# A change to a kernel

A Trainium2 kernel in Tile for eight cores. Each change is traced through the code before it is run; then its result is given, and at the end why.

## The inputs

From the reference program:

~~~python
D_MODEL = 1024
BATCH = 1
SEQ = 2048
DEPTH = 1
N_MIXERS = 2
POOL_EXPAND = 2
D_POOL = POOL_EXPAND * D_MODEL
POOL_WINDOWS = (2, 4, 8, 16)
N_POOL_GROUPS = len(POOL_WINDOWS)
POOL_GROUP = D_POOL // N_POOL_GROUPS
HEAD_DIM = 64
N_HEADS = D_MODEL // HEAD_DIM
N_KV = 4
HPG = N_HEADS // N_KV
D_ATT = N_HEADS * HEAD_DIM
D_KV = N_KV * HEAD_DIM
N_BRANCH = 3
CMP_BLOCK = 32
CMP_STRIDE = 16
CMP_HIDDEN = 4 * HEAD_DIM
SEL_BLOCK = 64
SEL_TOPN = 8
WINDOW = 256
Q_BLOCK = 64
NSA_SPLITS = (D_ATT, D_KV, D_KV, D_KV, D_KV, D_KV, D_KV, D_ATT, N_BRANCH * N_HEADS)
NSA_VALUE_SLOTS = (2, 4, 6)
D_NSA_IN = sum(NSA_SPLITS)
N_POOL_LAYERS = (DEPTH + N_MIXERS - 1) // N_MIXERS
N_NSA_LAYERS = DEPTH // N_MIXERS
DN_ALPHA = (2.0 * DEPTH) ** 0.25
DN_BETA = (8.0 * DEPTH) ** -0.25
LN_EPS = 1e-5
NEG_INF = -1e30
FORCE_SCORE = 1e9
kernel_name = 'hybrid_pool_nsa_deepnorm'
_drawn_inputs = setup_float32
def setup_float32(seed: int = 0) -> dict:
    key = jax.random.key(0)
    k = jax.random.split(key, 16)
    nA, nB = N_POOL_LAYERS, N_NSA_LAYERS
    def nrm(kk, shape, scale):
        return jax.random.normal(kk, shape, jnp.float32) * scale
    pool_col = jnp.asarray(np.concatenate([np.full(D_POOL, DN_BETA), np.ones(D_POOL)]), dtype=jnp.float32)
    nsa_col = jnp.asarray(np.concatenate([np.full(n, DN_BETA if s in NSA_VALUE_SLOTS else 1.0)
                                          for s, n in enumerate(NSA_SPLITS)]), dtype=jnp.float32)
    return {
        'x': nrm(k[0], (BATCH, SEQ, D_MODEL), 1.0),
        'ln_g': 1.0 + nrm(k[1], (DEPTH, D_MODEL), 0.02),
        'ln_b': nrm(k[2], (DEPTH, D_MODEL), 0.02),
        'pool_w_in': nrm(k[3], (nA, D_MODEL, 2 * D_POOL), D_MODEL ** -0.5) * pool_col,
        'pool_w_grp': nrm(k[4], (nA, N_POOL_GROUPS, POOL_GROUP, POOL_GROUP), POOL_GROUP ** -0.5),
        'pool_scale': 1.0 + nrm(k[5], (nA, D_POOL), 0.02),
        'pool_w_out': nrm(k[6], (nA, D_POOL, D_MODEL), D_POOL ** -0.5 * DN_BETA),
        'nsa_w_in': nrm(k[7], (nB, D_MODEL, D_NSA_IN), D_MODEL ** -0.5) * nsa_col,
        'nsa_cmp_pos_k': nrm(k[8], (nB, CMP_BLOCK, HEAD_DIM), 0.02),
        'nsa_cmp_w1_k': nrm(k[9], (nB, CMP_BLOCK * HEAD_DIM, CMP_HIDDEN), (CMP_BLOCK * HEAD_DIM) ** -0.5),
        'nsa_cmp_w2_k': nrm(k[10], (nB, CMP_HIDDEN, HEAD_DIM), CMP_HIDDEN ** -0.5),
        'nsa_cmp_pos_v': nrm(k[11], (nB, CMP_BLOCK, HEAD_DIM), 0.02),
        'nsa_cmp_w1_v': nrm(k[12], (nB, CMP_BLOCK * HEAD_DIM, CMP_HIDDEN), (CMP_BLOCK * HEAD_DIM) ** -0.5),
        'nsa_cmp_w2_v': nrm(k[13], (nB, CMP_HIDDEN, HEAD_DIM), CMP_HIDDEN ** -0.5),
        'nsa_w_out': nrm(k[14], (nB, D_ATT, D_MODEL), D_ATT ** -0.5 * DN_BETA),
    }
def setup_float32(seed=0):
    import zlib
    import numpy as np
    out = dict(_drawn_inputs(seed))
    spreads = {}
    factors = {'ln_b': 2.781, 'pool_scale': 8.0}
    for name, (base, spread) in spreads.items():
        noise = np.random.default_rng([zlib.crc32(name.encode()), seed]).standard_normal(out[name].shape)
        drawn = base * np.exp(spread * noise) if base else spread * noise
        out[name] = __import__('jax').numpy.asarray(drawn.astype(out[name].dtype))
    for name, factor in factors.items():
        out[name] = (out[name] * factor).astype(out[name].dtype)
    return out
def setup_inputs():
    return {k: jnp.asarray(v).astype(jnp.bfloat16) for k, v in setup_float32(0).items()}
~~~

## The kernel

This version passes the check below.

~~~python
import numpy as np
import concourse.bass as bass
from concourse import mybir
from concourse.libnrt import PhysicalAddress, get_dma_mask_from_physical
from concourse.masks import make_identity
from concourse.replica_groups import logical_to_physical_core_id
BF = mybir.dt.bfloat16
F32 = mybir.dt.float32
ALU = mybir.AluOpType
AF = mybir.ActivationFunctionType
ET = mybir.EngineType
S, D, DP, NG = 2048, 1024, 2048, 4
WINS = (2, 4, 8, 16)
ALPHA = 2.0 ** 0.25 * 1.0
EPS = 1e-5
GROUPS = [list(range(8))]
def input_shard_spec():
    return {"pool_w_grp": (None, ("core_a", "core_b"), None, None)}
def core_table():
    t = np.zeros((8, 72), np.float32)
    for r in range(8):
        t[r, 0] = 0.0 if r == 0 else 1.0
        t[r, 1] = 1.0 / WINS[r // 2]
        for g, w in enumerate(WINS):
            for j in range(16):
                t[r, 8 + g * 16 + j] = w / min(r * 256 + j + 1, w)
    return t
def rank0_of(arm):
    base = arm.logical - arm.logical % 8
    return base
def kernel(tc, ins, outs):
    nc = tc.nc
    x, win, wgrp = ins["x"], ins["pool_w_in"], ins["pool_w_grp"]
    wout, scale_in = ins["pool_w_out"], ins["pool_scale"]
    ln_g, ln_b = ins["ln_g"], ins["ln_b"]
    out = outs[0]
    alpha = 2.0 ** 0.25
    table = nc.inline_tensor(core_table(), name="core_table")
    with tc.sbuf_pool(name="const", bufs=1) as cp, tc.psum_pool(name="acc", bufs=4) as ps, tc.psum_pool(
        name="yps", bufs=1
    ) as yps:
        ident = cp.tile([128, 128], BF, name="ident")
        make_identity(nc, ident[:])
        epsT = cp.tile([128, 1], F32, name="epsT")
        nc.vector.memset(epsT[:], EPS)
        tab = cp.tile([128, 72], F32, name="tab")
        xn = cp.tile([128, 2, D], BF, name="xn")
        xh = cp.tile([16, D], BF, name="xh")
        xT = cp.tile([128, 8, 272], BF, name="xT")
        xp = cp.tile([128, NG, 8, 256], BF, name="xp")
        sz = cp.tile([128, 16, 256], BF, name="sz")
        gT = cp.tile([128, 16, 256], BF, name="gT")
        wo = cp.tile([128, 16, D], BF, name="wo")
        gB = cp.tile([128, D], BF, name="gB")
        bB = cp.tile([128, D], BF, name="bB")
        scn = cp.tile([16, 128], BF, name="scn")
        scT = cp.tile([128, 16], F32, name="scT")
        wcm = cp.tile([128, 4, 512], BF, name="wcm")
        wca = cp.tile([128, 8, 4 * 512], BF, name="wca")
        r32 = cp.tile([128, D], F32, name="r32")
        yb = cp.tile([128, 2, D], BF, name="yb")
        st = cp.tile([128, 2, 2, 6], F32, name="st")
        mv = cp.tile([128, 2, 2], F32, name="mv")
        rs = cp.tile([128, 2, 2], F32, name="rs")
        pid = nc.sync.partition_id()
        pida = nc.scalar.partition_id()
        with tc.sbuf_pool(name="early", bufs=1) as ep:
            wz = ep.tile([128, 4, 8, 512], BF, name="wz")
            wu = ep.tile([128, 4, 512], BF, name="wu")
            wuT = ep.tile([128, 4, 4, 128], BF, name="wuT")
            wg = ep.tile([128, 4, 512], BF, name="wg")
            sA = ep.tile([128, 8, 272], BF, name="sA")
            sB = ep.tile([128, 8, 272], BF, name="sB")
            xw = ep.tile([128, 8, 272], BF, name="xw")
            kh, grp = pid % 2, pid // 2
            nc.sync.dma_start(
                out=wu[:],
                in_=win[0, bass.ds(kh * 512, 512), bass.ds(grp * 512, 512)].rearrange("(a p) c -> p a c", p=128),
            )
            nc.scalar.dma_start(
                out=xn[:], in_=x[0, bass.ds(pida * 256, 256), :].rearrange("(a p) c -> p a c", p=128)
            )
            nc.sync.dma_start(out=wg[:], in_=wgrp[0, 0].rearrange("(a p) c -> p a c", p=128))
            nc.scalar.dma_start(out=xh[:], in_=x[0, bass.ds(((pida + 7) % 8) * 256 + 240, 16), :])
            nc.scalar.dma_start(out=tab[:], in_=table[bass.ds(pida, 1), :].broadcast_to([128, 72]))
            for b in range(4):
                nc.sync.dma_start(
                    out=wz[:, b],
                    in_=win[0, :, DP + b * 512 : DP + (b + 1) * 512].rearrange("(a p) c -> p a c", p=128),
                )
            nc.gpsimd.dma_start(out=scn[:], in_=scale_in[0].rearrange("(a p) -> a p", p=128))
            nc.gpsimd.dma_start(out=gB[:], in_=ln_g[0:1, :].broadcast_to([128, D]))
            nc.gpsimd.dma_start(out=bB[:], in_=ln_b[0:1, :].broadcast_to([128, D]))
            for a in range(4):
                pt = ps.tile([128, 4, 128], BF, name="pt", tag="acc")
                for c in range(4):
                    nc.tensor.transpose(pt[:, c], wu[:, a, c * 128 : (c + 1) * 128], ident[:])
                nc.vector.tensor_copy(wuT[:, :, a, :], pt[:])
            for tt in range(2):
                for h in range(2):
                    pt = ps.tile([128, 4, 128], BF, name="ptx", tag="acc")
                    for c in range(4):
                        k = h * 4 + c
                        nc.tensor.transpose(pt[:, c], xn[:, tt, k * 128 : (k + 1) * 128], ident[:])
                    nc.scalar.copy(xT[:, h * 4 : h * 4 + 4, 16 + tt * 128 : 16 + (tt + 1) * 128], pt[:])
            pth = ps.tile([128, 8, 16], BF, name="pth", tag="acc")
            for k in range(8):
                nc.tensor.transpose(pth[:, k], xh[:, k * 128 : (k + 1) * 128], ident[:16, :16])
            nc.vector.tensor_scalar(
                out=xT[:, :, 0:16], in0=pth[:], scalar1=tab[:, 0:1], scalar2=None, op0=ALU.mult
            )
            psc = ps.tile([128, 16], BF, name="psc", tag="acc")
            nc.tensor.transpose(psc[:], scn[:], ident[:16, :16])
            nc.vector.tensor_copy(scT[:], psc[:])
            for a in range(4):
                pw = ps.tile([128, 512], F32, name="pw", tag="acc")
                for c in range(4):
                    nc.tensor.matmul(pw[:], wuT[:, c, a, :], wg[:, c, :], start=(c == 0), stop=(c == 3))
                nc.scalar.activation(wcm[:, a, :], pw[:], AF.Copy, scale=tab[:, 1:2])
            with tc.collective(replica_groups=GROUPS, shared_outs=[wca[:]], sems=1) as cc:
                inc = cc.remote_dma_broadcast_einops(
                    wca[:], wcm[:].rearrange("p a c -> p (a c)"), remote_sem=cc.sems[0], repeat="R p f -> S p R f"
                )
                cc.wait_inc(cc.sems[0], inc, acquire=[wca[:]])
            for q in range(4):
                nc.sync.dma_start(
                    out=wo[:, q * 4 : q * 4 + 4],
                    in_=wout[0, q * 512 : (q + 1) * 512, :].rearrange("(a p) c -> p a c", p=128),
                )
            for c2 in range(8):
                pz = ps.tile([128, 2, 256], F32, name="pz", tag="acc")
                for i in range(2):
                    c = c2 * 2 + i
                    for k in range(8):
                        nc.tensor.matmul(
                            pz[:, i],
                            wz[:, c // 4, k, (c % 4) * 128 : (c % 4 + 1) * 128],
                            xT[:, k, 16:272],
                            start=(k == 0),
                            stop=(k == 7),
                        )
                nc.scalar.activation(sz[:, c2 * 2 : c2 * 2 + 2], pz[:], AF.Silu)
            prev, lo = xT, 0
            for g, w in enumerate(WINS):
                cur = sA if g % 2 == 0 else sB
                hw = w // 2
                nlo = lo + hw
                nc.vector.tensor_tensor(
                    out=cur[:, :, nlo:272], in0=prev[:, :, nlo:272], in1=prev[:, :, nlo - hw : 272 - hw], op=ALU.add
                )
                nc.vector.tensor_scalar(
                    out=xw[:, :, 16:272], in0=xT[:, :, 16:272], scalar1=float(w), scalar2=None, op0=ALU.mult
                )
                nc.vector.tensor_tensor(
                    out=xp[:, g, :, 16:256], in0=cur[:, :, 32:272], in1=xw[:, :, 32:272], op=ALU.subtract
                )
                fix = cp.tile([128, 8, 16], F32, name="fix", bufs=2)
                nc.vector.tensor_tensor(
                    out=fix[:],
                    in0=cur[:, :, 16:32],
                    in1=tab[:, 8 + g * 16 : 24 + g * 16].unsqueeze(1).broadcast_to([128, 8, 16]),
                    op=ALU.mult,
                )
                nc.vector.tensor_tensor(
                    out=xp[:, g, :, 0:16], in0=fix[:], in1=xw[:, :, 16:32], op=ALU.subtract
                )
                prev, lo = cur, nlo
        with tc.sbuf_pool(name="late", bufs=1) as lp:
            rbuf = [lp.tile([128, 8, D], BF, name=f"rbuf{t}") for t in range(2)]
            for c2 in range(8):
                pm = ps.tile([128, 2, 256], F32, name="pm", tag="acc")
                for i in range(2):
                    c = c2 * 2 + i
                    g, dc = c // 4, c % 4
                    for k in range(8):
                        off = (k % 4) * 512 + dc * 128
                        nc.tensor.matmul(
                            pm[:, i],
                            wca[:, 2 * g + k // 4, off : off + 128],
                            xp[:, g, k, :],
                            start=(k == 0),
                            stop=(k == 7),
                        )
                for i in range(2):
                    c = c2 * 2 + i
                    nc.vector.scalar_tensor_tensor(
                        out=gT[:, c],
                        in0=pm[:, i],
                        scalar=scT[:, c : c + 1],
                        in1=sz[:, c],
                        op0=ALU.mult,
                        op1=ALU.mult,
                    )
            with tc.collective(replica_groups=GROUPS, shared_outs=[rbuf[0][:], rbuf[1][:]], sems=2) as cc:
                for tt in range(2):
                    for h in range(2):
                        py = yps.tile([128, 512], F32, name=f"py{tt}{h}")
                        sl = slice(h * 512, (h + 1) * 512)
                        for c in range(16):
                            nc.tensor.matmul(
                                py[:],
                                gT[:, c, tt * 128 : (tt + 1) * 128],
                                wo[:, c, sl],
                                start=(c == 0),
                                stop=(c == 15),
                            )
                        nc.vector.scalar_tensor_tensor(
                            out=r32[:, sl], in0=xn[:, tt, sl], scalar=alpha, in1=py[:], op0=ALU.mult, op1=ALU.add
                        )
                        nc.vector.bn_stats(st[:, tt, h], r32[:, sl])
                    nc.vector.bn_aggr(mv[:, tt], st[:, tt])
                    nc.scalar.activation(rs[:, tt, 1:2], mv[:, tt, 1:2], AF.Sqrt, bias=epsT[:])
                    nc.vector.reciprocal(rs[:, tt, 0:1], rs[:, tt, 1:2])
                    for h in range(2):
                        sl = slice(h * 512, (h + 1) * 512)
                        nc.vector.tensor_scalar(
                            out=r32[:, sl],
                            in0=r32[:, sl],
                            scalar1=mv[:, tt, 0:1],
                            scalar2=rs[:, tt, 0:1],
                            op0=ALU.subtract,
                            op1=ALU.mult,
                        )
                        nc.vector.tensor_tensor(out=r32[:, sl], in0=r32[:, sl], in1=gB[:, sl], op=ALU.mult)
                        nc.vector.tensor_tensor(out=yb[:, tt, sl], in0=r32[:, sl], in1=bB[:, sl], op=ALU.add)
                    for arm in tc.SwitchCoreId([ET.Pool, ET.SP]):
                        rank = arm.logical % 8
                        dst_phys = logical_to_physical_core_id(arm.logical - rank, arm.node_id_4) % 128
                        mask = get_dma_mask_from_physical(arm.pa.phys % 128, dst_phys)
                        if rank == 0:
                            cc.wait_entry_barrier(synchronizes=[rbuf[tt][:]])
                            total = 0
                            for r in range(1, 8):
                                src = logical_to_physical_core_id(arm.logical + r, arm.node_id_4) % 128
                                total += bin(get_dma_mask_from_physical(src, dst_phys)).count("1")
                            cc.wait_inc(cc.sems[tt], total, acquire=[rbuf[tt][:]])
                            nc.sync.dma_start(out=out[0, tt * 128 : tt * 128 + 128, :], in_=yb[:, tt])
                            nc.sync.dma_start(
                                out=out[0].rearrange("(r t p) c -> p r t c", t=2, p=128)[:, 1:8, tt],
                                in_=rbuf[tt][:, 1:8],
                            )
                        else:
                            pa = PhysicalAddress.from_phys(dst_phys)
                            cc.remote_dma(
                                rbuf[tt][:, rank],
                                yb[:, tt],
                                remote_sem=cc.sems[tt],
                                pid=pa.pnc,
                                routing_id=pa.rid,
                                dma_engine_mask=mask,
                            )
~~~

## The check

Each version is built for the chip and then run in the instruction-level simulator with its race detector on. The run must end, and the outputs must be finite and agree with the reference within bounds. A version can fail by a data race, a semaphore race, a deadlock, NaN or inf, wrong values, a read of memory that it has not written, or a refusal by the build. The simulator fills memory that was never written with NaN and refuses most reads of bytes that still belong to an earlier tile. Tile gives a tile its slot at its first write; tiles of one tag take their slots in the order in which the code first writes them, while other ready work may be reordered; a deadlock over slots is found when the kernel is built.

## Change 1, to the kernel above

~~~diff
--- before.py
+++ after.py
@@ -11,8 +11,9 @@
 ET = mybir.EngineType
 S, D, DP, NG = 2048, 1024, 2048, 4
 WINS = (2, 4, 8, 16)
-ALPHA = 2.0 ** 0.25 * 1.0
+ALPHA = 2.0 ** 0.25
 EPS = 1e-5
+ORDER = (1, 2, 4, 5, 3, 6, 7)
 GROUPS = [list(range(8))]
 def input_shard_spec():
     return {"pool_w_grp": (None, ("core_a", "core_b"), None, None)}
@@ -25,121 +26,142 @@
             for j in range(16):
                 t[r, 8 + g * 16 + j] = w / min(r * 256 + j + 1, w)
     return t
-def rank0_of(arm):
-    base = arm.logical - arm.logical % 8
-    return base
 def kernel(tc, ins, outs):
     nc = tc.nc
     x, win, wgrp = ins["x"], ins["pool_w_in"], ins["pool_w_grp"]
     wout, scale_in = ins["pool_w_out"], ins["pool_scale"]
     ln_g, ln_b = ins["ln_g"], ins["ln_b"]
     out = outs[0]
-    alpha = 2.0 ** 0.25
     table = nc.inline_tensor(core_table(), name="core_table")
-    with tc.sbuf_pool(name="const", bufs=1) as cp, tc.psum_pool(name="acc", bufs=4) as ps, tc.psum_pool(
-        name="yps", bufs=1
-    ) as yps:
+    with tc.sbuf_pool(name="const", bufs=1) as cp, tc.psum_pool(name="acc", bufs=8) as ps:
+        def bank(shape, dtype, name):
+            return ps.tile(shape, dtype, name=name, tag="acc")
         ident = cp.tile([128, 128], BF, name="ident")
         make_identity(nc, ident[:])
+        warm = cp.tile([128, 512], BF, name="warm")
+        nc.vector.memset(warm[:], 0.0)
         epsT = cp.tile([128, 1], F32, name="epsT")
-        nc.vector.memset(epsT[:], EPS)
+        nc.vector.memset(epsT[:], EPS / (ALPHA * ALPHA))
+        junk = cp.tile([128, 1], F32, name="junk")
+        nc.scalar.activation(junk[:], epsT[:], AF.Silu)
         tab = cp.tile([128, 72], F32, name="tab")
         xn = cp.tile([128, 2, D], BF, name="xn")
         xh = cp.tile([16, D], BF, name="xh")
         xT = cp.tile([128, 8, 272], BF, name="xT")
-        xp = cp.tile([128, NG, 8, 256], BF, name="xp")
+        xp = [cp.tile([128, 8, 256], BF, name=f"xp{g}") for g in range(NG)]
         sz = cp.tile([128, 16, 256], BF, name="sz")
         gT = cp.tile([128, 16, 256], BF, name="gT")
-        wo = cp.tile([128, 16, D], BF, name="wo")
+        wo = [cp.tile([128, 4, D], BF, name=f"wo{q}") for q in range(4)]
         gB = cp.tile([128, D], BF, name="gB")
         bB = cp.tile([128, D], BF, name="bB")
         scn = cp.tile([16, 128], BF, name="scn")
         scT = cp.tile([128, 16], F32, name="scT")
-        wcm = cp.tile([128, 4, 512], BF, name="wcm")
-        wca = cp.tile([128, 8, 4 * 512], BF, name="wca")
-        r32 = cp.tile([128, D], F32, name="r32")
-        yb = cp.tile([128, 2, D], BF, name="yb")
-        st = cp.tile([128, 2, 2, 6], F32, name="st")
-        mv = cp.tile([128, 2, 2], F32, name="mv")
-        rs = cp.tile([128, 2, 2], F32, name="rs")
-        pid = nc.sync.partition_id()
-        pida = nc.scalar.partition_id()
+        wcm = cp.tile([128, 2, 4, 256], BF, name="wcm")
+        wca = [cp.tile([128, 8, 1024], BF, name=f"wca{p}") for p in range(2)]
+        yb = [cp.tile([128, D], BF, name=f"yb{t}") for t in range(2)]
         with tc.sbuf_pool(name="early", bufs=1) as ep:
-            wz = ep.tile([128, 4, 8, 512], BF, name="wz")
+            wz = [ep.tile([128, 8, 512], BF, name=f"wz{b}") for b in range(4)]
             wu = ep.tile([128, 4, 512], BF, name="wu")
             wuT = ep.tile([128, 4, 4, 128], BF, name="wuT")
             wg = ep.tile([128, 4, 512], BF, name="wg")
             sA = ep.tile([128, 8, 272], BF, name="sA")
             sB = ep.tile([128, 8, 272], BF, name="sB")
             xw = ep.tile([128, 8, 272], BF, name="xw")
-            kh, grp = pid % 2, pid // 2
-            nc.sync.dma_start(
-                out=wu[:],
-                in_=win[0, bass.ds(kh * 512, 512), bass.ds(grp * 512, 512)].rearrange("(a p) c -> p a c", p=128),
-            )
-            nc.scalar.dma_start(
-                out=xn[:], in_=x[0, bass.ds(pida * 256, 256), :].rearrange("(a p) c -> p a c", p=128)
-            )
-            nc.sync.dma_start(out=wg[:], in_=wgrp[0, 0].rearrange("(a p) c -> p a c", p=128))
+            def load_wz(b, k0, k1):
+                nc.sync.dma_start(
+                    out=wz[b][:, k0:k1],
+                    in_=win[0, k0 * 128 : k1 * 128, DP + b * 512 : DP + (b + 1) * 512].rearrange(
+                        "(a p) c -> p a c", p=128
+                    ),
+                )
+            with tc.manual_schedule(engines={ET.SP}):
+                load_wz(0, 0, 2)
+                pid = nc.sync.partition_id()
+                kh, grp = pid % 2, pid // 2
+                load_wz(0, 2, 8)
+                nc.sync.dma_start(
+                    out=wu[:],
+                    in_=win[0, bass.ds(kh * 512, 512), bass.ds(grp * 512, 512)].rearrange("(a p) c -> p a c", p=128),
+                )
+                nc.sync.dma_start(out=wg[:], in_=wgrp[0, 0].rearrange("(a p) c -> p a c", p=128))
+                for b in range(1, 4):
+                    load_wz(b, 0, 8)
+            pida = nc.scalar.partition_id()
+            for tt in range(2):
+                nc.scalar.dma_start(out=xn[:, tt], in_=x[0, bass.ds(pida * 256 + tt * 128, 128), :])
             nc.scalar.dma_start(out=xh[:], in_=x[0, bass.ds(((pida + 7) % 8) * 256 + 240, 16), :])
             nc.scalar.dma_start(out=tab[:], in_=table[bass.ds(pida, 1), :].broadcast_to([128, 72]))
-            for b in range(4):
-                nc.sync.dma_start(
-                    out=wz[:, b],
-                    in_=win[0, :, DP + b * 512 : DP + (b + 1) * 512].rearrange("(a p) c -> p a c", p=128),
-                )
             nc.gpsimd.dma_start(out=scn[:], in_=scale_in[0].rearrange("(a p) -> a p", p=128))
-            nc.gpsimd.dma_start(out=gB[:], in_=ln_g[0:1, :].broadcast_to([128, D]))
-            nc.gpsimd.dma_start(out=bB[:], in_=ln_b[0:1, :].broadcast_to([128, D]))
-            for a in range(4):
-                pt = ps.tile([128, 4, 128], BF, name="pt", tag="acc")
-                for c in range(4):
-                    nc.tensor.transpose(pt[:, c], wu[:, a, c * 128 : (c + 1) * 128], ident[:])
-                nc.vector.tensor_copy(wuT[:, :, a, :], pt[:])
-            for tt in range(2):
-                for h in range(2):
-                    pt = ps.tile([128, 4, 128], BF, name="ptx", tag="acc")
+            with tc.manual_schedule(engines={ET.PE}):
+                pwm = bank([128, 512], F32, "pwm")
+                for i in range(9):
+                    nc.tensor.matmul(pwm[:], warm[:, 0:128], warm[:], start=True, stop=True)
+                for tt in range(2):
+                    for h in range(2):
+                        pt = bank([128, 4, 128], BF, "ptx")
+                        for c in range(4):
+                            k = h * 4 + c
+                            nc.tensor.transpose(pt[:, c], xn[:, tt, k * 128 : (k + 1) * 128], ident[:])
+                        dst = xT[:, h * 4 : h * 4 + 4, 16 + tt * 128 : 16 + (tt + 1) * 128]
+                        if h == 0:
+                            nc.scalar.copy(dst, pt[:])
+                        else:
+                            nc.vector.tensor_copy(dst, pt[:])
+                def zchunk(c2):
+                    pz = bank([128, 2, 256], F32, "pz")
+                    for i in range(2):
+                        c = c2 * 2 + i
+                        for k in range(8):
+                            nc.tensor.matmul(
+                                pz[:, i],
+                                wz[c // 4][:, k, (c % 4) * 128 : (c % 4 + 1) * 128],
+                                xT[:, k, 16:272],
+                                start=(k == 0),
+                                stop=(k == 7),
+                            )
+                    nc.scalar.activation(sz[:, c2 * 2 : c2 * 2 + 2], pz[:], AF.Silu)
+                zchunk(0)
+                pth = bank([128, 8, 16], BF, "pth")
+                for k in range(8):
+                    nc.tensor.transpose(pth[:, k], xh[:, k * 128 : (k + 1) * 128], ident[:16, :16])
+                nc.vector.tensor_scalar(
+                    out=xT[:, :, 0:16], in0=pth[:], scalar1=tab[:, 0:1], scalar2=None, op0=ALU.mult
+                )
+                zchunk(1)
+                for a in range(4):
+                    pt = bank([128, 4, 128], BF, "pt")
                     for c in range(4):
-                        k = h * 4 + c
-                        nc.tensor.transpose(pt[:, c], xn[:, tt, k * 128 : (k + 1) * 128], ident[:])
-                    nc.scalar.copy(xT[:, h * 4 : h * 4 + 4, 16 + tt * 128 : 16 + (tt + 1) * 128], pt[:])
-            pth = ps.tile([128, 8, 16], BF, name="pth", tag="acc")
-            for k in range(8):
-                nc.tensor.transpose(pth[:, k], xh[:, k * 128 : (k + 1) * 128], ident[:16, :16])
-            nc.vector.tensor_scalar(
-                out=xT[:, :, 0:16], in0=pth[:], scalar1=tab[:, 0:1], scalar2=None, op0=ALU.mult
-            )
-            psc = ps.tile([128, 16], BF, name="psc", tag="acc")
-            nc.tensor.transpose(psc[:], scn[:], ident[:16, :16])
-            nc.vector.tensor_copy(scT[:], psc[:])
-            for a in range(4):
-                pw = ps.tile([128, 512], F32, name="pw", tag="acc")
-                for c in range(4):
-                    nc.tensor.matmul(pw[:], wuT[:, c, a, :], wg[:, c, :], start=(c == 0), stop=(c == 3))
-                nc.scalar.activation(wcm[:, a, :], pw[:], AF.Copy, scale=tab[:, 1:2])
-            with tc.collective(replica_groups=GROUPS, shared_outs=[wca[:]], sems=1) as cc:
-                inc = cc.remote_dma_broadcast_einops(
-                    wca[:], wcm[:].rearrange("p a c -> p (a c)"), remote_sem=cc.sems[0], repeat="R p f -> S p R f"
-                )
-                cc.wait_inc(cc.sems[0], inc, acquire=[wca[:]])
-            for q in range(4):
-                nc.sync.dma_start(
-                    out=wo[:, q * 4 : q * 4 + 4],
-                    in_=wout[0, q * 512 : (q + 1) * 512, :].rearrange("(a p) c -> p a c", p=128),
-                )
-            for c2 in range(8):
-                pz = ps.tile([128, 2, 256], F32, name="pz", tag="acc")
-                for i in range(2):
-                    c = c2 * 2 + i
-                    for k in range(8):
-                        nc.tensor.matmul(
-                            pz[:, i],
-                            wz[:, c // 4, k, (c % 4) * 128 : (c % 4 + 1) * 128],
-                            xT[:, k, 16:272],
-                            start=(k == 0),
-                            stop=(k == 7),
+                        nc.tensor.transpose(pt[:, c], wu[:, a, c * 128 : (c + 1) * 128], ident[:])
+                    nc.vector.tensor_copy(wuT[:, :, a, :], pt[:])
+                psc = bank([128, 16], BF, "psc")
+                nc.tensor.transpose(psc[:], scn[:], ident[:16, :16])
+                nc.vector.tensor_scalar(
+                    out=scT[:], in0=psc[:], scalar1=1.0 / ALPHA, scalar2=None, op0=ALU.mult
+                )
+                for a in range(4):
+                    pw = bank([128, 2, 256], F32, "pw")
+                    for c in range(4):
+                        nc.tensor.matmul(pw[:], wuT[:, c, a, :], wg[:, c, :], start=(c == 0), stop=(c == 3))
+                    nc.scalar.activation(wcm[:, :, a, :], pw[:], AF.Copy, scale=tab[:, 1:2])
+                for c2 in range(2, 8):
+                    zchunk(c2)
+            with tc.collective(replica_groups=GROUPS, shared_outs=[wca[0][:], wca[1][:]], sems=2) as cc:
+                for p in range(2):
+                    inc = cc.remote_dma_broadcast_einops(
+                        wca[p][:],
+                        wcm[:, p].rearrange("p a c -> p (a c)"),
+                        remote_sem=cc.sems[p],
+                        repeat="R p f -> S p R f",
+                    )
+                    cc.wait_inc(cc.sems[p], inc, acquire=[wca[p][:]])
+                with tc.issue_after(cc.last_trigger.ins):
+                    for q in range(4):
+                        nc.gpsimd.dma_start(
+                            out=wo[q][:],
+                            in_=wout[0, q * 512 : (q + 1) * 512, :].rearrange("(a p) c -> p a c", p=128),
                         )
-                nc.scalar.activation(sz[:, c2 * 2 : c2 * 2 + 2], pz[:], AF.Silu)
+                    nc.gpsimd.dma_start(out=gB[:], in_=ln_g[0:1, :].broadcast_to([128, D]))
+                    nc.gpsimd.dma_start(out=bB[:], in_=ln_b[0:1, :].broadcast_to([128, D]))
             prev, lo = xT, 0
             for g, w in enumerate(WINS):
                 cur = sA if g % 2 == 0 else sB
@@ -152,7 +174,7 @@
                     out=xw[:, :, 16:272], in0=xT[:, :, 16:272], scalar1=float(w), scalar2=None, op0=ALU.mult
                 )
                 nc.vector.tensor_tensor(
-                    out=xp[:, g, :, 16:256], in0=cur[:, :, 32:272], in1=xw[:, :, 32:272], op=ALU.subtract
+                    out=xp[g][:, :, 16:256], in0=cur[:, :, 32:272], in1=xw[:, :, 32:272], op=ALU.subtract
                 )
                 fix = cp.tile([128, 8, 16], F32, name="fix", bufs=2)
                 nc.vector.tensor_tensor(
@@ -162,90 +184,103 @@
                     op=ALU.mult,
                 )
                 nc.vector.tensor_tensor(
-                    out=xp[:, g, :, 0:16], in0=fix[:], in1=xw[:, :, 16:32], op=ALU.subtract
+                    out=xp[g][:, :, 0:16], in0=fix[:], in1=xw[:, :, 16:32], op=ALU.subtract
                 )
                 prev, lo = cur, nlo
         with tc.sbuf_pool(name="late", bufs=1) as lp:
             rbuf = [lp.tile([128, 8, D], BF, name=f"rbuf{t}") for t in range(2)]
-            for c2 in range(8):
-                pm = ps.tile([128, 2, 256], F32, name="pm", tag="acc")
-                for i in range(2):
-                    c = c2 * 2 + i
-                    g, dc = c // 4, c % 4
-                    for k in range(8):
-                        off = (k % 4) * 512 + dc * 128
-                        nc.tensor.matmul(
-                            pm[:, i],
-                            wca[:, 2 * g + k // 4, off : off + 128],
-                            xp[:, g, k, :],
-                            start=(k == 0),
-                            stop=(k == 7),
-                        )
-                for i in range(2):
-                    c = c2 * 2 + i
-                    nc.vector.scalar_tensor_tensor(
-                        out=gT[:, c],
-                        in0=pm[:, i],
-                        scalar=scT[:, c : c + 1],
-                        in1=sz[:, c],
-                        op0=ALU.mult,
-                        op1=ALU.mult,
-                    )
-            with tc.collective(replica_groups=GROUPS, shared_outs=[rbuf[0][:], rbuf[1][:]], sems=2) as cc:
+            with tc.manual_schedule(engines={ET.PE}):
+                for p in range(2):
+                    for g in range(NG):
+                        pm = bank([128, 2, 256], F32, "pm")
+                        for i in range(2):
+                            for k in range(8):
+                                off = (k % 4) * 256 + i * 128
+                                nc.tensor.matmul(
+                                    pm[:, i],
+                                    wca[p][:, 2 * g + k // 4, off : off + 128],
+                                    xp[g][:, k, :],
+                                    start=(k == 0),
+                                    stop=(k == 7),
+                                )
+                        for i in range(2):
+                            c = g * 4 + p * 2 + i
+                            nc.vector.scalar_tensor_tensor(
+                                out=gT[:, c],
+                                in0=pm[:, i],
+                                scalar=scT[:, c : c + 1],
+                                in1=sz[:, c],
+                                op0=ALU.mult,
+                                op1=ALU.mult,
+                            )
+                cols = ((0, 512), (512, 256), (768, 256))
+                pys = []
                 for tt in range(2):
-                    for h in range(2):
-                        py = yps.tile([128, 512], F32, name=f"py{tt}{h}")
-                        sl = slice(h * 512, (h + 1) * 512)
+                    py = []
+                    for c0, n in cols:
+                        b = bank([128, n], F32, "py")
                         for c in range(16):
                             nc.tensor.matmul(
-                                py[:],
+                                b[:],
                                 gT[:, c, tt * 128 : (tt + 1) * 128],
-                                wo[:, c, sl],
+                                wo[c // 4][:, c % 4, c0 : c0 + n],
                                 start=(c == 0),
                                 stop=(c == 15),
                             )
-                        nc.vector.scalar_tensor_tensor(
-                            out=r32[:, sl], in0=xn[:, tt, sl], scalar=alpha, in1=py[:], op0=ALU.mult, op1=ALU.add
+                            if c == 0:
+                                for e in range(c0 // 128, (c0 + n) // 128):
+                                    nc.tensor.matmul(
+                                        b[:, e * 128 - c0 : e * 128 - c0 + 128],
+                                        xT[:, e, 16 + tt * 128 : 16 + (tt + 1) * 128],
+                                        ident[:],
+                                        start=False,
+                                        stop=False,
+                                    )
+                        py.append(b)
+                    pys.append(py)
+            with tc.collective(replica_groups=GROUPS, shared_outs=[rbuf[0][:], rbuf[1][:]], sems=14) as cc:
+                for tt in range(2):
+                    st = lp.tile([128, 3, 6], F32, name="st", bufs=2)
+                    mv = lp.tile([128, 2], F32, name="mv", bufs=2)
+                    sd = lp.tile([128, 3], F32, name="sd", bufs=2)
+                    for j in range(3):
+                        nc.vector.bn_stats(st[:, j], pys[tt][j][:])
+                    nc.vector.bn_aggr(mv[:], st[:])
+                    nc.scalar.activation(sd[:, 0:1], mv[:, 1:2], AF.Sqrt, bias=epsT[:])
+                    nc.vector.reciprocal(sd[:, 1:2], sd[:, 0:1])
+                    nc.vector.scalar_tensor_tensor(
+                        out=sd[:, 2:3], in0=mv[:, 0:1], scalar=-1.0, in1=sd[:, 1:2], op0=ALU.mult, op1=ALU.mult
+                    )
+                    tn = lp.tile([128, D], BF, name="tn", bufs=2)
+                    for j, (c0, n) in enumerate(cols):
+                        sl = slice(c0, c0 + n)
+                        nc.scalar.activation(
+                            tn[:, sl], pys[tt][j][:], AF.Identity, bias=sd[:, 2:3], scale=sd[:, 1:2]
                         )
-                        nc.vector.bn_stats(st[:, tt, h], r32[:, sl])
-                    nc.vector.bn_aggr(mv[:, tt], st[:, tt])
-                    nc.scalar.activation(rs[:, tt, 1:2], mv[:, tt, 1:2], AF.Sqrt, bias=epsT[:])
-                    nc.vector.reciprocal(rs[:, tt, 0:1], rs[:, tt, 1:2])
-                    for h in range(2):
-                        sl = slice(h * 512, (h + 1) * 512)
-                        nc.vector.tensor_scalar(
-                            out=r32[:, sl],
-                            in0=r32[:, sl],
-                            scalar1=mv[:, tt, 0:1],
-                            scalar2=rs[:, tt, 0:1],
-                            op0=ALU.subtract,
-                            op1=ALU.mult,
-                        )
-                        nc.vector.tensor_tensor(out=r32[:, sl], in0=r32[:, sl], in1=gB[:, sl], op=ALU.mult)
-                        nc.vector.tensor_tensor(out=yb[:, tt, sl], in0=r32[:, sl], in1=bB[:, sl], op=ALU.add)
+                    for sl in (slice(0, 512), slice(512, 1024)):
+                        nc.vector.tensor_tensor(out=tn[:, sl], in0=tn[:, sl], in1=gB[:, sl], op=ALU.mult)
+                        nc.vector.tensor_tensor(out=yb[tt][:, sl], in0=tn[:, sl], in1=bB[:, sl], op=ALU.add)
                     for arm in tc.SwitchCoreId([ET.Pool, ET.SP]):
                         rank = arm.logical % 8
-                        dst_phys = logical_to_physical_core_id(arm.logical - rank, arm.node_id_4) % 128
-                        mask = get_dma_mask_from_physical(arm.pa.phys % 128, dst_phys)
+                        phys = lambda r: logical_to_physical_core_id(arm.logical - rank + r, arm.node_id_4) % 128
+                        mask = lambda r: get_dma_mask_from_physical(phys(r), phys(0))
                         if rank == 0:
                             cc.wait_entry_barrier(synchronizes=[rbuf[tt][:]])
-                            total = 0
-                            for r in range(1, 8):
-                                src = logical_to_physical_core_id(arm.logical + r, arm.node_id_4) % 128
-                                total += bin(get_dma_mask_from_physical(src, dst_phys)).count("1")
-                            cc.wait_inc(cc.sems[tt], total, acquire=[rbuf[tt][:]])
-                            nc.sync.dma_start(out=out[0, tt * 128 : tt * 128 + 128, :], in_=yb[:, tt])
-                            nc.sync.dma_start(
-                                out=out[0].rearrange("(r t p) c -> p r t c", t=2, p=128)[:, 1:8, tt],
-                                in_=rbuf[tt][:, 1:8],
-                            )
+                            nc.sync.dma_start(out=out[0, tt * 128 : tt * 128 + 128, :], in_=yb[tt][:])
+                            for r in ORDER:
+                                cc.wait_inc(
+                                    cc.sems[tt * 7 + r - 1], bin(mask(r)).count("1"), acquire=[rbuf[tt][:, r]]
+                                )
+                                nc.sync.dma_start(
+                                    out=out[0, r * 256 + tt * 128 : r * 256 + tt * 128 + 128, :], in_=rbuf[tt][:, r]
+                                )
                         else:
-                            pa = PhysicalAddress.from_phys(dst_phys)
+                            pa = PhysicalAddress.from_phys(phys(0))
                             cc.remote_dma(
                                 rbuf[tt][:, rank],
-                                yb[:, tt],
-                                remote_sem=cc.sems[tt],
+                                yb[tt][:],
+                                remote_sem=cc.sems[tt * 7 + rank - 1],
                                 pid=pa.pnc,
                                 routing_id=pa.rid,
-                                dma_engine_mask=mask,
-                            )
+                                dma_engine_mask=mask(rank),
+                            )
~~~

### Trace

1. The diff in order.
   - Constants: `ALPHA`, `ORDER`; `rank0_of` and `alpha` go.
   - PSUM: pools `acc` (4) and `yps` (4 names) become one `acc` pool with 8 slots.
   - New tiles `warm`, `junk`; `epsT` is now `EPS / (ALPHA * ALPHA)`.
   - `xp`, `wo`, `wca`, `yb`, `wz` are split into lists; `wcm` becomes `[128, 2, 4, 256]`.
   - Loads are reordered under a manual SP order; `xn` loads in two halves.
   - PE work is in manual order: 9 warm matmuls, transposes, `zchunk`, `pw`.
   - The weight exchange becomes two broadcasts on two semaphores; `wo`, `gB`, `bB` load from gpsimd after `last_trigger`.
   - The `pm` loop runs by half p, then group g; `py` has three column pieces, with the residual added on the PE.
   - The norm reads PSUM directly; `r32` goes.
   - The gather uses 14 semaphores, one per tt and sender.

2. Does the scale algebra hold? The old value is LN(alpha·x + y) with `EPS`. The new one computes x + y/alpha: `scT` carries `1.0 / ALPHA`, a per-channel factor linear in `gT` and so in y. Variance shrinks by alpha², and `epsT` shrinks by the same, so the normalised result is identical. `ALPHA` is 2^0.25, the reference's `DN_ALPHA` at depth 1. This closes.

3. Residual on the PE. For piece (512, 256), `range(c0 // 128, (c0 + n) // 128)` gives e = 4, 5 at offsets 0 and 128. lhsT is `xT[:, e, 16 + tt*128 : ...]` (feature × token), rhs is `ident`, so the product is token × feature, feature block e. Piece (768, 256) gives e = 6, 7; piece (0, 512) gives 0..3. Eight blocks, each once per tt. Is the group sound? c = 0 has `start=True` over all n columns, setting the bits; the identity matmuls have `start=False` and add; c = 1..15 add. The Trainium skill (PSUM) says a matmul without the first flag adds where the bit is set. Each `b` sits alone in a bank, so no other start clears it. The columns 16:272 of `xT` hold this core's own tokens, and `xT` is in `const`, so it is alive. Closed.

4. PSUM slots. All tiles carry tag `acc`, 8 slots, 8 banks of 2 KiB; the largest tile is 512 fp32 = 2 KiB. Counting on: pwm, 4 ptx, pz, pth, pz fill the 8 slots; pt takes the next released one. Every holder has a reader that depends on nothing later: ptx by ACT/DVE copies, pz by Silu, pt by DVE, pw by ACT. `pwm` has no reader and frees after its ninth matmul. Then 8 `pm`, each freed by the DVE gate, and 6 `py` held together: 6 ≤ 8. Their readers come after the manual block, but no seventh or eighth holder needs them. Could the manual PE order close a cycle? zchunk(0) waits for `wz[0]` and `xT`; the pw group waits for `wu`/`wg`, all SP loads with no wait on PE. pm waits for `wca`, whose senders need `wcm`, earlier in PE order on every core. No cycle.

5. Exchange layout. pw is `[128, 2, 256]`, 512 columns as `wg[:, c, :]` supplies; `wcm[:, :, a, :]` has the same [128, 2, 256]. Half p flattens to a*256 + j. The reader takes `off = (k % 4) * 256 + i * 128`: for k = 0, i = 0, off 0; k = 5, i = 1, off 384; k = 7, i = 1, off 896, ending at 1024. Column in group is p*256 + i*128, and `c = g * 4 + p * 2 + i` is the matching channel block: p = 1, g = 3, i = 1 gives 15. Sender index 2g + k//4 matches kh = pid % 2 and grp = pid // 2. All 16 c are written before `py` reads them. Each broadcast has its own semaphore and its own `wca[p]`, acquired. Even if the waits serialise, every core fires p = 0 before it waits. Closed.

6. Loads. `wz[0]` arrives as k 0:2 and 2:8, the rest 0:8; all used rows are written. `wo[c // 4][:, c % 4]` covers row 512q + a*128, as the load does. `warm` is memset before its matmuls and `epsT` before `junk`. `xn` is written for both tt.

7. Space. `const` loses `r32` (4 KiB) and gains `warm` (1 KiB); `late` gains `tn`, 4 KiB over two slots, and small statistics, but overlays an `early` of about 57 KiB, larger than its roughly 37 KiB. No pressure.

8. The norm. `bn_stats` reads PSUM fp32 widths 512, 256, 256, each within one bank. Does `bn_aggr` weight pieces of unequal length? Six numbers per piece leave room for counts, but the Trainium skill does not say; if it averaged equally, statistics would shift by a few percent. This stays a residual doubt. The ACT pass computes rstd·in − mean·rstd with `scale=sd[:, 1:2]`, `bias=sd[:, 2:3]`, both fp32 [128,1]; the skill's ScalarE page allows per-partition pointers and PSUM input. `tn` is bf16, so two more bf16 roundings than before, around half a percent; `ln_b` is small, and the output is bf16 too.

9. Bank conflicts. DVE statistics on tt = 0 may run while the PE writes tt = 1, but those are different banks. The ACT reads of `pys[tt][j]` follow `bn_aggr`, so follow all DVE reads of those banks. Closed.

10. Gather. Indices `tt*7 + r - 1` run 0..6 and 7..13, so 14 exactly. Rank 0 waits for the bit count of `mask(r)`; sender r passes `mask(rank)` with the same phys(r) and phys(0): `arm.logical - rank + r` is the sender's own logical id there. The lambdas are called inside their arm, so no late binding. `ORDER` holds 1..7 once each. Each output DMA in the `ORDER` loop reads `rbuf[tt][:, r]`, the slice acquired; slice 0 is never read. Output rows r*256 + tt*128 match the old rearrangement. The barrier still synchronises `rbuf[tt]`, which overlays `early`. Each semaphore now has one incrementer, tighter than before.

11. The riskiest new access is rank 0's DMA from `rbuf[tt][:, r]` without a wait for all senders; `cc.wait_inc(cc.sems[tt * 7 + r - 1], ...)` acquiring that same slice closes it. The remaining doubts are the unequal statistics pieces and the extra bf16 roundings, both wrong-value risks, plus builder handling of the 14 semaphores. No line shows a fault, so a pass is expected.

Verdict before the run: it passes the check (chance of passing: 84 in 100).

### Result

The version passed the check.

## Why change 1 passed

A near version produced NaN or inf:

~~~text
concourse.bass_interp.WorkerFailure: Worker process crashed during simulation: 1 (exit code 1), 2 (exit code 1), 3 (exit code 1), 4 (exit code 1), 5 (exit code 1), 6 (exit code 1), 7 (exit code 1), 8 (exit code 1)
Worker 1 raised bass_rust.NonfiniteError: psc_273 has 2048 nan elements, 100%
(The other workers' errors are in this exception's `raised`, and on stderr.)
~~~

From that version to this one:

~~~diff
--- before.py
+++ after.py
@@ -42,7 +42,5 @@
         nc.vector.memset(warm[:], 0.0)
         epsT = cp.tile([128, 1], F32, name="epsT")
-        nc.vector.memset(epsT[:], EPS)
-        alphaT = cp.tile([128, 1], F32, name="alphaT")
-        nc.vector.memset(alphaT[:], ALPHA)
+        nc.vector.memset(epsT[:], EPS / (ALPHA * ALPHA))
         junk = cp.tile([128, 1], F32, name="junk")
         nc.scalar.activation(junk[:], epsT[:], AF.Silu)
@@ -94,4 +92,5 @@
             nc.scalar.dma_start(out=xh[:], in_=x[0, bass.ds(((pida + 7) % 8) * 256 + 240, 16), :])
             nc.scalar.dma_start(out=tab[:], in_=table[bass.ds(pida, 1), :].broadcast_to([128, 72]))
+            nc.gpsimd.dma_start(out=scn[:], in_=scale_in[0].rearrange("(a p) -> a p", p=128))
             with tc.manual_schedule(engines={ET.PE}):
                 pwm = bank([128, 512], F32, "pwm")
@@ -164,5 +163,4 @@
                     nc.gpsimd.dma_start(out=gB[:], in_=ln_g[0:1, :].broadcast_to([128, D]))
                     nc.gpsimd.dma_start(out=bB[:], in_=ln_b[0:1, :].broadcast_to([128, D]))
-            nc.gpsimd.dma_start(out=scn[:], in_=scale_in[0].rearrange("(a p) -> a p", p=128))
             prev, lo = xT, 0
             for g, w in enumerate(WINS):
@@ -192,5 +190,4 @@
         with tc.sbuf_pool(name="late", bufs=1) as lp:
             rbuf = [lp.tile([128, 8, D], BF, name=f"rbuf{t}") for t in range(2)]
-            t32 = lp.tile([128, D], BF, name="t32", bufs=2)
             with tc.manual_schedule(engines={ET.PE}):
                 for p in range(2):
@@ -250,6 +247,6 @@
                         nc.vector.bn_stats(st[:, j], pys[tt][j][:])
                     nc.vector.bn_aggr(mv[:], st[:])
-                    nc.scalar.activation(sd[:, 0:1], mv[:, 1:2], AF.Sqrt, bias=epsT[:], scale=ALPHA * ALPHA)
-                    nc.vector.tensor_tensor(out=sd[:, 1:2], in0=alphaT[:], in1=sd[:, 0:1], op=ALU.divide)
+                    nc.scalar.activation(sd[:, 0:1], mv[:, 1:2], AF.Sqrt, bias=epsT[:])
+                    nc.vector.reciprocal(sd[:, 1:2], sd[:, 0:1])
                     nc.vector.scalar_tensor_tensor(
                         out=sd[:, 2:3], in0=mv[:, 0:1], scalar=-1.0, in1=sd[:, 1:2], op0=ALU.mult, op1=ALU.mult
~~~

The easiest place to break was the order in which `scn` is written and read. The change rebuilds the region around it: `nc.tensor.transpose(psc[:], scn[:], ident[:16, :16])` now stands inside the manual PE block, and the `gB` and `bB` loads that followed the `scn` load move behind `cc.last_trigger`. The `scn` load stays ahead of the block: `nc.gpsimd.dma_start(out=scn[:], in_=scale_in[0].rearrange("(a p) -> a p", p=128))`. Tile therefore sees a write and then a read, and makes the transpose wait for the DMA.

In the near version that line stands after the collective, below the transpose. A read traced first gives no wait on the later load; the load is only held behind the read. The transpose takes never-written bytes, which the simulator fills with NaN. The message fits: `psc_273 has 2048 nan elements, 100%`, and `psc` is `[128, 16]`, 2048 elements. The one error printed, worker 1's, names `psc`, which is written before any norm tile.

The deciding rule comes from the code's order and the tool's dependency tracking: the writer must be traced before the reader. The other risks hold: each `py` accumulates alone in its bank, and each `rbuf[tt][:, r]` is acquired on its own semaphore. Since `cc.wait_inc` holds no engine, it is the acquire that makes the output DMA wait.

On a chip. No chip run of this version is shown, and a pass in the simulator leaves that open.

The trace in hindsight. The forecast was right. Steps 3, 4, 5 and 10 carried it, on residual accumulation, slots, exchange layout and gather. The recounts agree: eight holders fill the slots, six `py` fit, offsets 384 and 896 and channel 15 are right, and indices run 0 to 13.

The gap is step 6, which checks when loads arrive but omits `scn`, the load the near version broke; step 4's list of readers also leaves out `pth` and `psc`.

Step 8's unequal statistics pieces rested on a guess about `bn_aggr`. The pass settles that the statistics and the extra bf16 roundings stay within bounds here. It also settles step 11's doubt that the builder accepts 14 semaphores.

To carry over. When loads and their readers are regrouped in a Tile kernel, check for each loaded tile, small constants such as `scn` included, that its load stands in the code before its first reader.
